# A change to a kernel

A Trainium2 kernel in raw Bass. Each change is traced through the code before it is run; then its result is given, and at the end why.

## The inputs

From the reference program:

~~~python
D_MODEL = 1024
BATCH = 1
SEQ = 512
DEPTH = 1
DEC_BATCH = 8
DEC_SEQ = 8
PAST_LEN = 4096
PAGE_SIZE = 128
MIX_WIDTH = D_MODEL
SGU_WIDTH = MIX_WIDTH // 2
CONV_WIDTH = MIX_WIDTH - SGU_WIDTH
SGU_HEADS = 4
SGU_HEAD_DIM = SGU_WIDTH // SGU_HEADS
CHUNK = 128
CONV_K = 31
MEM_TOKENS = 256
X_HEADS = 4
X_HEAD_DIM = D_MODEL // X_HEADS
FFN_DIM = 4 * D_MODEL
IN_COLS = 2 * SGU_WIDTH + 2 * CONV_WIDTH
EPS = 1e-6
kernel_name = 'hymba_sgu_conformer_macaron_decoder_step'
_drawn_inputs = setup_inputs
def setup_inputs(seed: int = 0) -> dict:
    key = jax.random.key(seed)
    ks = iter(jax.random.split(key, 48))
    def nrm(shape, scale):
        return jax.random.normal(next(ks), shape, jnp.float32) * scale
    def gain(shape):
        return 1.0 + nrm(shape, 0.02)
    L = DEPTH
    d = D_MODEL
    return {
        'x_prompt': nrm((BATCH, SEQ, d), 1.0),
        'x_sample': nrm((DEC_BATCH, DEC_SEQ, d), 1.0),
        'mem_prompt': nrm((BATCH, MEM_TOKENS, d), 1.0),
        'cache_mem_k': nrm((L, DEC_BATCH, MEM_TOKENS, X_HEADS, X_HEAD_DIM), 1.0),
        'cache_mem_v': nrm((L, DEC_BATCH, MEM_TOKENS, X_HEADS, X_HEAD_DIM), 1.0),
        'state_conv': nrm((L, DEC_BATCH, CONV_K - 1, CONV_WIDTH), 0.5),
        'ffn1_g_pre': gain((L, d)),
        'ffn1_w_gate': nrm((L, d, FFN_DIM), d ** -0.5),
        'ffn1_w_up': nrm((L, d, FFN_DIM), d ** -0.5),
        'ffn1_w_down': nrm((L, FFN_DIM, d), FFN_DIM ** -0.5),
        'ffn1_g_post': gain((L, d)),
        'mix_g_pre': gain((L, d)),
        'mix_w_in': nrm((L, d, IN_COLS), d ** -0.5),
        'sgu_ln_g': gain((L, SGU_WIDTH)),
        'sgu_ln_b': nrm((L, SGU_WIDTH), 0.02),
        'sgu_w_s': nrm((L, SGU_HEADS, CHUNK, CHUNK), CHUNK ** -0.5),
        'sgu_b_s': 1.0 + nrm((L, SGU_HEADS, CHUNK), 0.02),
        'conv_w': nrm((L, CONV_K, CONV_WIDTH), CONV_K ** -0.5),
        'conv_b': nrm((L, CONV_WIDTH), 0.02),
        'conv_ln_g': gain((L, CONV_WIDTH)),
        'conv_ln_b': nrm((L, CONV_WIDTH), 0.02),
        'mix_w_out': nrm((L, MIX_WIDTH, d), MIX_WIDTH ** -0.5),
        'mix_g_post': gain((L, d)),
        'mem_g': gain((L, d)),
        'xattn_g_pre': gain((L, d)),
        'xattn_w_q': nrm((L, d, X_HEADS * X_HEAD_DIM), d ** -0.5),
        'xattn_w_k': nrm((L, d, X_HEADS * X_HEAD_DIM), d ** -0.5),
        'xattn_w_v': nrm((L, d, X_HEADS * X_HEAD_DIM), d ** -0.5),
        'xattn_w_o': nrm((L, X_HEADS * X_HEAD_DIM, d), (X_HEADS * X_HEAD_DIM) ** -0.5),
        'xattn_g_post': gain((L, d)),
        'ffn2_g_pre': gain((L, d)),
        'ffn2_w_gate': nrm((L, d, FFN_DIM), d ** -0.5),
        'ffn2_w_up': nrm((L, d, FFN_DIM), d ** -0.5),
        'ffn2_w_down': nrm((L, FFN_DIM, d), FFN_DIM ** -0.5),
        'ffn2_g_post': gain((L, d)),
    }
def setup_inputs(seed=0):
    import zlib
    import numpy as np
    out = dict(_drawn_inputs(seed))
    spreads = {}
    factors = {'ffn1_g_pre': 3.885,
     'ffn1_g_post': 5.909,
     'sgu_ln_g': 8.091,
     'sgu_ln_b': 8.57,
     'sgu_b_s': 4.702,
     'conv_b': 4.197,
     'conv_ln_g': 7.084,
     'conv_ln_b': 8.0,
     'mix_g_post': 4.064,
     'mem_g': 2.911,
     'xattn_g_pre': 4.992,
     'xattn_g_post': 18.973,
     'ffn2_g_pre': 28.985,
     'ffn2_g_post': 47.087}
    for name, (base, spread) in spreads.items():
        noise = np.random.default_rng([zlib.crc32(name.encode()), seed]).standard_normal(out[name].shape)
        drawn = base * np.exp(spread * noise) if base else spread * noise
        out[name] = __import__('jax').numpy.asarray(drawn.astype(out[name].dtype))
    for name, factor in factors.items():
        out[name] = (out[name] * factor).astype(out[name].dtype)
    return out
~~~

## The kernel

This version passes the check below. Parts that the changes do not touch are left out, as marked.

~~~python
from contextlib import ExitStack
import concourse.bass as bass
from concourse import mybir
F32 = mybir.dt.float32
F32R = mybir.dt.float32r
ACT = mybir.ActivationFunctionType
ALU = mybir.AluOpType
AX_X = mybir.AxisListType.X
ds = bass.ds
PARTS = 2
PDT = F32R
PRODUCTS = [(0, 0), (0, 1), (1, 0)]
P = 128
D = 1024
KT = D // P
FFN = 4096
SEQ = 512
NB = 8
DEC = 8
T = SEQ + NB * DEC
HALF = T // 2
FOLD = T // 4
BLOCKS = FFN // D
MEM = 256
MT = MEM // P
HEADS = 4
SGW = 512
CW = 512
CT = CW // P
TAPS = 31
LEFT = TAPS - 1
GLU_S = LEFT + SEQ
GLU_W = GLU_S + NB * (LEFT + DEC)
EPS = 1e-6
TT = 5
JOBS_PER_BLOCK = 3 * KT
SLABS_PER_BLOCK = JOBS_PER_BLOCK // 2
GROUPS = 8
KH = KT // 2
RAW = 2
P1, P5, P6, P2, P7, P4, P3 = range(7)
def token_tile(i):
    return i * P, (P if i < 4 else NB * DEC)
class Plan:
# ... lines 45 to 47 left out
        self.aux = {}
        self.base = {}
    def job_run(self, name, count):
        self.base[name] = (self.jobs, self.n)
        self.jobs += count
        self.n += count
    def use(self, *names):
        for name in names:
            self.aux[name] = (len(self.aux), self.n)
            self.n += 1
def make_plan():
# ... lines 59 to 67 stand in the diff
    pl.job_run("sv0", 1)
    pl.job_run("sv1", 1)
    pl.use("vt0")
# ... lines 71 to 81 left out
    pl.job_run("v0", 4)
    pl.use("cmean", "sg0", "sg1", "cvar", "sg2", "sg3")
    pl.job_run("v4", 4)
    pl.use("ktok0", "ktok1")
    pl.job_run("out", 8)
    pl.use("post2", "vtok0", "vtok1", "glup", "glus", "pre3")
    pl.job_run("q", 8)
    for i in range(4):
        pl.use(f"sc{i}")
        for b in (2 * i, 2 * i + 1):
            pl.use(f"kta{b}", f"ktb{b}")
# ... lines 93 to 102 left out
def build(nc, a, out):
    pl = make_plan()
# ... lines 105 to 113 left out
    with ctx:
# ... lines 115 to 141 left out
        osm = sb("osm", [P, CW])
        gsm = sb("gsm", [P, CT, NB * DEC])
# ... lines 144 to 151 left out
        raw = sb("raw", [P, RAW, KT, 256])
        rr = views("region_r", [("R", [P, T], F32), ("acc", [P, T], F32)], [("part", [P, 4, HALF], F32)])
        rw = views("region_w", [("wp", [P, 2, PARTS, KT, P], PDT), ("kT", [P, KT, MEM], F32), ("vtok", [P, MT, D], F32)],
# ... lines 155 to 161 stand in the diff
        ra = views("region_a", [("nb", [P, 7, PARTS, KH, HALF], PDT)], [("n", [P, PARTS, KT, T], PDT)],
# ... lines 163 to 168 stand in the diff
                   [("a3", [P, above], F32), ("kring", [P, 3, MT, D], F32)],
                   [("a4", [P, above], F32), ("ytok", [P, TT, D], F32)])
        rm = views("region_mid", [("mid", [P, PARTS, KT, T], PDT)],
# ... lines 172 to 180 left out
        nb, n, pT, kts, vx, vT, ktok = (ra[k] for k in ("nb", "n", "pT", "kts", "vx", "vT", "ktok"))
        mid, prob, k3, qs = rm["mid"], rm["prob"], rm["k3"], rm["qs"]
# ... lines 183 to 185 left out
        xin, memraw, sv, glu, kring, ytok = (ra[k] for k in ("xin", "memraw", "sv", "glu", "kring", "ytok"))
        sq, sil, psm, os_ = (rt[k] for k in ("sq", "sil", "psm", "os"))
# ... lines 188 to 191 left out
        STAGE = {"ffn1": 0, "ffn2": 1}
# ... lines 193 to 198 left out
        B11, B12, B21, B22 = f[:, k1, t1], f[:, k1, t2], f[:, k2, t1], f[:, k2, t2]
        ROOTS = {"plain": (1.0, 0), "half": (4.0, 1), "query": (float(D // HEADS), 2)}
        GAINS = ["ffn1_g_pre", "ffn1_g_post", "mix_g_pre", "mix_g_post", "mem_g", "xattn_g_pre",
                 "xattn_g_post", "ffn2_g_pre", "ffn2_g_post"]
# ... lines 203 to 208 stand in the diff
        loaded = [sem(f"loaded{i}") for i in range(RAW)]
        whi, wlo = sem("whi"), sem("wlo")
# ... lines 211 to 218 left out
        mem_sq, mem_rt, mem_rs, mem_n = (sem(x) for x in ("mem_sq", "mem_rt", "mem_rs", "mem_n"))
        gate_out, gate_scaled, k_stored, v_stored = (sem(x) for x in ("gate_out", "gate_scaled", "k_stored", "v_stored"))
        normed, turned_b, b_hi, b_lo = sem("normed"), sem("turned_b"), sem("b_hi"), sem("b_lo")
# ... lines 222 to 225 left out
        p1_copied, p6_copied, p7_copied, c22_done = (sem(x) for x in ("p1_copied", "p6_copied", "p7_copied", "c22_done"))
        c21_silu, c11_silu, c22_silu = (sem(x) for x in ("c21_silu", "c11_silu", "c22_silu"))
# ... lines 228 to 234 stand in the diff
                sums[f"{s}{i}"] = made
        sums["cmean"] = {"summed": sem("cmean_summed")}
# ... lines 237 to 247 stand in the diff
        taps_scaled, taps_added = sem("taps_scaled"), sem("taps_added")
        mx_ready, rs_ready, p_ready = sem("mx_ready"), sem("rs_ready"), sem("p_ready")
# ... lines 250 to 252 left out
        vs_used, gs_ready = sem("vs_used"), sem("gs_ready")
        stored, y_stored = sem("stored"), sem("y_stored")
        y_turned, y_out_a, y_out_v = (sem(x) for x in ("y_turned", "y_out_a", "y_out_v"))
        def slot(u):
            return slots[u % 4]
# ... lines 258 to 261 left out
        def aux(name):
            return slot(pl.aux[name][1])
        def flat(s):
            return s[:, :, :].rearrange("p a b -> p (a b)")
        def eight(s):
            return flat(s).rearrange("p (t c) -> p t c", c=P)
# ... lines 268 to 275 left out
        def wait_aux(eng, name):
            eng.wait_ge(filled, pl.aux[name][0] + 1)
        def wait_slot(pe, u, plus=0):
            if u >= 4:
                pe.wait_ge(slot_free[u % 4], u // 4 + plus)
        def wait_use_freed(eng, u):
            eng.wait_ge(slot_free[u % 4], u // 4 + 1)
        def wait_freed(eng, name):
            wait_use_freed(eng, pl.aux[name][1])
        def free(ins, u):
            ins.then_inc(slot_free[u % 4], 1)
        def free_aux(ins, name):
            free(ins, pl.aux[name][1])
# ... lines 289 to 307 left out
        def prepared(J):
            return J - sum(j < J for j in KV) - sum(j < J for j in WINOGRAD)
        def two_before(J):
            J -= 2
            while is_kv(J):
                J -= 2
            return J
# ... lines 315 to 422 left out
        def _(pool):
# ... lines 424 to 466 left out
            pool.dma_start(cv_p[0, 0, :, :], sv[:, 3]).then_inc(stored, 16)
            pool.dma_start(cv_s.rearrange("l b s c -> (l b s) c"), sv[0:NB * DEC, 4]).then_inc(stored, 16)
            for name, dst, rows, done in (("ktok", mem_k_o, ktok, k_stored), ("vtok", mem_v_o, vtok, v_stored)):
                for t in range(MT):
                    wait_freed(pool, f"{name}{t}")
                pool.dma_start(dst.rearrange("l b (t p) h d -> p (l b t) (h d)", p=P), rows[:, :, :]).then_inc(done, 16)
            wait_freed(pool, "glup")
            pool.dma_start(cs_p[0, 0, :, :], osm[64:64 + LEFT, :]).then_inc(stored, 16)
# ... lines 475 to 482 stand in the diff
                else:
                    wait_aux(pool, f"ktb{b - 4}")
                dst = kring[:, b % 4] if b % 4 < 3 else k3[:, :, :]
                pool.dma_start(dst, ck[b].rearrange("(t p) d -> p t d", p=P)).then_inc(ld_k[b % 4], 16)
# ... lines 487 to 500 left out
        def _(act):
            def prepare(J, b=0, products=None):
                if isinstance(b, int):
                    J, b = J + JOBS_PER_BLOCK * b, 0
                if is_kv(J) or J >= pl.jobs:
                    return
                s = J // 2
# ... lines 508 to 516 stand in the diff
                if not is_kv(J):
                    prepare(two_behind(J))
                elif name == "v4" and i >= 2:
                    prepare(J + 2)
                act.wait_ge(job_done, J + 1)
                src = slot(u)[:, 0, 0:cols] if cols else slot(u)[:, :, 0:HALF]
                free(nc.scalar.activation(dst if cols else halves(dst), src, ACT.Copy), u)
            def square(name, t, src):
                if t >= 2:
# ... lines 526 to 536 stand in the diff
                act.wait_ge(spread, NORMS.index(name) + 1)
                nc.scalar.activation(R[:, 0:HALF], spread_of(name, 0), ACT.Copy)
                free_aux(nc.scalar.activation(R[:, HALF:T], spread_of(name, 1), ACT.Copy), name)
# ... lines 540 to 543 left out
            def pre_norm(post, pre, g, job, kind="plain", dst=n):
# ... lines 545 to 562 stand in the diff
            def ffn(name, post, beside=None):
                J0, u0 = pl.base[name]
                def b_high(dst, src):
                    nc.scalar.activation(dst, src, ACT.Copy).then_inc(b_hi, 1)
# ... lines 567 to 578 stand in the diff
                        act.wait_ge(job_done, J0 + 4)
                        high(e, sil[:, e])
                def second_pair():
                    for k, (dst, src) in enumerate(((P5, B11), (P7, B12), (P6, B22))):
                        act.wait_ge(turned_b, 4 * STAGE[name] + k + 1)
                        b_high(nb[:, dst, 0], src)
                    for e in range(2):
                        prepare(J0 + 6 + e)
                        act.wait_ge(job_done, J0 + 4 + e + 1)
# ... lines 588 to 654 left out
                def groups(g0, b):
                    for g in range(g0, GROUPS):
                        last, after_up = g == GROUPS - 1, g % 2 == 0 and g > g0
# ... lines 658 to 704 left out
                with act.Fori(1, BLOCKS - 1) as b:
# ... lines 706 to 720 stand in the diff
                act.dma_start(graw[row:row + rows, :], src).then_inc(ld_small, 16)
# ... lines 722 to 737 left out
            def memory_roots():
                act.wait_ge(ld_mem, 16)
                for t in range(MT):
                    if t:
                        act.wait_ge(mem_sq, t)
                    nc.scalar.activation(memjunk, memraw[:, t], ACT.Square, accum_out=mss[:, t:t + 1]).then_inc(mem_sq, 1)
# ... lines 744 to 755 stand in the diff
                prepare(pl.base["glu0"][0] + 4 + e)
            for r in range(2):
# ... lines 758 to 760 left out
                for ct in range(CT):
                    dst = glu[:, ct, GLU_S + 38 * 4 * r:GLU_S + 38 * 4 * (r + 1)].rearrange("p (b k) -> p b k", b=4)[:, :, 0:LEFT]
# ... lines 763 to 768 stand in the diff
                    if ct == 0:
                        wait_freed(act, "state0")
                        wait_freed(act, "state1")
                    if ct >= 2:
                        act.wait_ge(taps_added, ct - 1)
# ... lines 774 to 842 left out
            for t in range(CT):
                act.wait_ge(act_b, t + 1)
                nc.scalar.activation(mid[:, 0, 4 + t], f[:, 4 + t], ACT.Copy).then_inc(mid_hi, 1)
# ... lines 846 to 849 left out
            def rows_turned(name, rows):
                for t in range(MT):
# ... lines 852 to 879 stand in the diff
                                     f[:, t, SEQ:T].rearrange("p (g b k) -> p g b k", g=2, b=4), ACT.Copy).then_inc(qs_ready, 1)
# ... lines 881 to 938 left out
            nc.scalar.activation(ytok[0:NB * DEC, 4], flat(aux("y4"))[0:NB * DEC, :], ACT.Copy).then_inc(y_out_a, 1)
        @block.vector
        def _(dve):
            V = nc.vector
            def prepare(J, b=0):
                if isinstance(b, int):
                    J, b = J + JOBS_PER_BLOCK * b, 0
                if is_kv(J) or J >= pl.jobs:
# ... lines 947 to 954 stand in the diff
                dve.wait_ge(*normed_to(name, "squared", t + 1))
                if t > 1:
                    dve.wait_ge(*normed_to(name, "added", t - 1))
                V.tensor_tensor(acc[:, :], sq[:, 0] if t == 1 else acc[:, :], sq[:, t % 2], ALU.add)\
                    .then_inc(sums[name]["added"], 1)
# ... lines 960 to 978 stand in the diff
                                               op0=ALU.mult, op1=ALU.mult).then_inc(sums[post]["scaled"], 1)
                    if 1 <= t <= KT:
                        dve.wait_ge(*normed_to(post, "scaled", t))
                        V.tensor_tensor(h[:, t - 1], h[:, t - 1], f[:, t - 1], ALU.add).then_inc(sums[post]["done"], 1)
# ... lines 983 to 990 stand in the diff
            def scale_gate(name, e):
                dve.wait_ge(gate_out, GATE0[name] + e + 1)
                V.tensor_tensor(sil[:, e], sil[:, e], R[:, :], ALU.mult).then_inc(gate_scaled, 1)
            def ffn(name, post, g_pre, beside=None):
                J0, u0 = pl.base[name]
                def b_low(k, dst, src):
                    dve.wait_ge(b_hi, 8 * STAGE[name] + k + 1)
                    V.tensor_tensor(dst[:, 1], src, dst[:, 0].bitcast(F32), ALU.subtract).then_inc(b_lo, 1)
# ... lines 999 to 1001 left out
                def multiply(i, e):
                    dve.wait_ge(job_done, J0 + i + 1)
                    free(V.tensor_tensor(halves(sil[:, e]), slot(u0 + i)[:, :, 0:HALF], halves(sil[:, e]), ALU.mult), u0 + i)
                def first_pair():
# ... lines 1006 to 1008 left out
                    for t in range(KT):
                        V.scalar_tensor_tensor(out=f[:, t], in0=h[:, t], scalar=gain[g_pre][t], in1=R[:, :],
# ... lines 1011 to 1024 stand in the diff
                        prepare(J0 + 4 + e)
# ... lines 1026 to 1028 left out
                def second_pair():
                    base = 4 * STAGE[name]
                    dve.wait_ge(b_lo, 8 * STAGE[name] + 4)
                    V.tensor_tensor(B11, B11, B12, ALU.subtract).then_inc(turned_b, 1)
# ... lines 1033 to 1126 left out
                def groups(g0, b):
                    for g in range(g0, GROUPS):
                        last, after_up = g == GROUPS - 1, g % 2 == 0 and g > g0
# ... lines 1130 to 1193 left out
                    down(b)
                last = BLOCKS - 1
# ... lines 1196 to 1203 stand in the diff
                o, m = token_tile(i)
                wait_aux(dve, f"x{i}")
                free_aux(V.tensor_copy(h[:, :, o:o + m], eight(aux(f"x{i}"))[:, :, 0:m]), f"x{i}")
            for i in range(TT):
# ... lines 1208 to 1215 stand in the diff
                dve.wait_ge(mem_rt, 1)
                V.reciprocal(mss, mss).then_inc(mem_rs, 1)
                dve.wait_ge(mem_rs, 1)
# ... lines 1219 to 1230 stand in the diff
                ct = 2 * g + e
                src = slot(u + 2 + e)
                dve.wait_ge(gate_scaled, GATE0[f"glu{g}"] + e + 1)
                dve.wait_ge(job_done, J + 2 + e + 1)
# ... lines 1235 to 1237 left out
                dst = glu[:, ct, GLU_S:GLU_W].rearrange("p (b k) -> p b k", b=NB)[:, :, LEFT:LEFT + DEC]
# ... lines 1239 to 1244 left out
            def conv(pair, beside):
                for e in range(2):
                    wait_use_freed(dve, pl.base[f"glu{pair}"][1] + 2 + e)
                for k in range(TAPS):
                    for step in beside.get(k, ()):
                        step()
                    done = 2 * (pair * TAPS + k)
                    for e in range(2):
                        ct = 2 * pair + e
                        w = convw[:, ct, k:k + 1]
                        dst, src = f[:, 4 + ct, 0:SEQ], glu[:, ct, k:k + SEQ]
# ... lines 1256 to 1317 left out
            for t in range(CT):
                ins = V.scalar_tensor_tensor(out=halves(f[:, 4 + t]), in0=aux("cmean")[:, :, 0:HALF], scalar=-1.0 / CW,
# ... lines 1320 to 1345 left out
            wait_freed(dve, "cvar")
# ... lines 1347 to 1350 left out
            for t in range(CT):
                dve.wait_ge(mid_hi, HI0["mix"] + 4 + t + 1)
                V.tensor_tensor(mid[:, 1, 4 + t], f[:, 4 + t], mid[:, 0, 4 + t].bitcast(F32), ALU.subtract)\
# ... lines 1354 to 1368 stand in the diff
                free_aux(V.tensor_copy(kts[:, b % 2, :, P:2 * P], eight(aux(f"ktb{b}"))), f"ktb{b}")
            def sample_scores(b):
# ... lines 1371 to 1413 left out
            dve.wait_ge(mid_hi, HI0["att"] + KT + 1)
            for g in range(2):
# ... lines 1416 to 1422 stand in the diff
            for i in (1, 3):
                dve.wait_ge(y_turned, 4 + i + 1)
                V.tensor_copy(ytok[:, i, 512:D], aux(f"y{i}")[:, 1, :]).then_inc(y_out_v, 1)
        @block.tensor
        def _(pe):
# ... lines 1428 to 1434 stand in the diff
            def start_job(name, i, b=0):
                J, u = pl.base[name][0] + i, pl.base[name][1] + i
                wait_slot(pe, u, 6 * b)
                pe.wait_ge(wlo, prepared(J) + 1 + b * KT)
                return J, u
            def job(name, i, X, need=None, b=0):
                J, u = start_job(name, i, b)
                for kt in range(KT):
                    if need:
                        need(kt)
                    job_products(J, u, X, kt)
# ... lines 1446 to 1455 left out
            def half_of(tile):
                return lambda part, kt, half: tile[:, part, kt, half * HALF:(half + 1) * HALF]
# ... lines 1458 to 1460 left out
            def turn(name, tiles):
                wait_slot(pe, pl.aux[name][1])
                for dst, src in tiles:
                    m = src.shape[0]
                    ins = pe.transpose(dst, src, ident[0:m, 0:m])
                ins.then_inc(filled, 1)
# ... lines 1467 to 1477 left out
            def sum_tile(name, t, count, src):
                if t == 0:
                    wait_slot(pe, pl.aux[name][1])
                if name == "cmean":
                    for half in range(2):
                        ins = pe.matmul(aux(name)[:, half, 0:HALF], ones[:, :], src[:, half * HALF:(half + 1) * HALF],
                                        start=t == 0, stop=t == count - 1)
                else:
                    ins = fold_in(name, src, t == 0, t == count - 1)
                if t < count - 1:
# ... lines 1488 to 1519 stand in the diff
                def operand(xi, kt, half):
                    k = kt % KH
# ... lines 1522 to 1566 left out
                def block_of(g0, b):
# ... lines 1568 to 1586 left out
                    first = start_job(name, 16, b)
# ... lines 1588 to 1591 left out
                    second = start_job(name, 17, b)
                    down_part(*second, range(0, 6))
                    down_part(*first, range(6, 8))
                    down_part(*second, range(6, 8))
# ... lines 1596 to 1607 stand in the diff
            for i in range(TT):
# ... lines 1609 to 1616 left out
            turn("convw", [(eight(aux("convw"))[:, ct, 0:TAPS], cwraw[:, ct * P:(ct + 1) * P]) for ct in range(CT)])
            pe.wait_ge(ld_ws, 16)
# ... lines 1619 to 1631 stand in the diff
                o, m = token_tile(i)
                pieces.append((flat(aux("rcol"))[0:m, i * P:(i + 1) * P], R[:, o:o + m]))
            wait_freed(pe, "pre2")
            turn("rcol", pieces)
            wait_freed(pe, "mem0")
            wait_freed(pe, "mem1")
# ... lines 1638 to 1673 left out
            for t in range(CT):
                pe.wait_ge(*normed_to("cvar", "squared", t + 1))
                sum_tile("cvar", t, CT, sq[:, t % 2])
# ... lines 1677 to 1697 stand in the diff
            def sample_scores(b):
# ... lines 1699 to 1763 left out
            for half in range(2):
                for kt in range(KT):
                    if half == 0:
                        wait_freed(pe, f"pv{kt}")
                    elif kt == 0:
# ... lines 1769 to 1775 stand in the diff
                job("o", i, half_of(mid))
            sum_squares("post3")
# ... lines 1778 to 1781 left out
            for kt in range(KT):
                pe.wait_ge(*normed_to("post4", "done", kt + 1))
# ... lines 1784 to 1815 left out
~~~

## The check

Each version is built for the chip and then run in the instruction-level simulator with its race detector on. The run must end, and the outputs must be finite and agree with the reference within bounds. A version can fail by a data race, a semaphore race, a deadlock, NaN or inf, wrong values, a read of memory that it has not written, or a refusal by the build. The simulator fills memory that was never written with NaN and refuses most reads of bytes that still belong to an earlier tile. The race detector takes semaphore waits and drains, with what follows from them, as order. Queue order serves between TensorE's matmuls and transposes, except in the row-tile case below; on another engine it does not order a compute instruction's write after an earlier compute instruction's read, whatever the distance. It also counts as data races, when nothing orders them, two engines on one PSUM bank and 32-partition quadrant, reads included; two matmuls from different row tiles of one tiling mode into one bank and quadrant; and two Pool instructions in which different Q7 cores both read or both write the same 16 partitions, the cores being counted from each operand's start partition. A wait on an engine's compute instruction covers its earlier compute instructions. Most reads of SBUF or PSUM bytes last written under another tensor's name are refused, padding included.

## Change 1, to the kernel above

~~~diff
--- before.py
+++ after.py
@@ -59,9 +59,9 @@
     pl = Plan()
     pl.use("x0", "x1", "gains", "x2", "x3", "x4", "convw", "spatial", "pre1")
     pl.job_run("ffn1", BLOCKS * JOBS_PER_BLOCK)
-    pl.use("post1", "mem0", "mem1", "pre2")
+    pl.use("post1", "pre2")
     pl.job_run("glu0", 4)
-    pl.use("state0", "state1")
+    pl.use("state0", "state1", "mem0", "mem1")
     pl.job_run("glu1", 4)
     pl.use("rcol")
     pl.job_run("k0", 2)
@@ -155,7 +155,8 @@
                    [("wu", [P, 7, PARTS, KH, P], PDT), ("q13", [P, 2, KH, P], F32)],
                    [("wp_", [P, 2, PARTS, KT, P], PDT), ("b12", [P, PARTS, KH, HALF], PDT)],
                    [("wpv", [P, 2, PARTS, KT, P], PDT), ("v5", [P, MT, D], F32)],
-                   [("wp__", [P, 2, PARTS, KT, P], PDT), ("kT_", [P, KT, MEM], F32), ("memT", [P, KT, MEM], F32)])
+                   [("wp__", [P, 2, PARTS, KT, P], PDT), ("kT_", [P, KT, MEM], F32), ("memT", [P, KT, MEM], F32)],
+                   [("wpx", [P, 2, PARTS, KT, P], PDT), ("mix_x", [P, PARTS, KT, P], PDT)])
         R, acc, part = (rr[k] for k in ("R", "acc", "part"))
         wp, kT, vtok, wu, q13, b12, memT, v5 = (rw[k] for k in ("wp", "kT", "vtok", "wu", "q13", "b12", "memT", "v5"))
         above = PARTS * KT * T
@@ -163,6 +164,8 @@
                    [("pT", [P, 8, SEQ], F32), ("kts", [P, 2, KT, MEM], F32)],
                    [("pT_", [P, 8, SEQ], F32), ("vx", [P, 2, MT, D], F32)],
                    [("vT", [P, KT, MEM], F32), ("ktok", [P, MT, D], F32)],
+                   [("xb", [P, 5 * PARTS * KH * HALF], PDT), ("ffn_x", [P, PARTS, KT, P], PDT)],
+                   [("xc", [P, above], PDT), ("q_x", [P, PARTS, KT, P], PDT)],
                    [("a0", [P, above], F32), ("xin", [P, TT, D], F32)],
                    [("a1", [P, above], F32), ("sv", [P, TT, SGW], F32), ("glu", [P, CT, GLU_W], F32)],
                    [("a2", [P, above], F32), ("memraw", [P, MT, D], F32)],
@@ -203,6 +206,27 @@
         gain = {name: [gvec[:, 8 * i + t:8 * i + t + 1] for t in range(KT)] for i, name in enumerate(GAINS)}
         CV0 = 8 * len(GAINS)
         convb, clg, clb = ([gvec[:, CV0 + 4 * i + t:CV0 + 4 * i + t + 1] for t in range(CT)] for i in range(3))
+        NORMED = {"ffn1": ra["ffn_x"], "glu0": rw["mix_x"], "q": ra["q_x"], "ffn2": ra["ffn_x"]}
+        def weights(J):
+            for name, place in NORMED.items():
+                i = J - pl.base[name][0]
+                if i in (1, 3):
+                    return place
+                if i == 2:
+                    return wp[:, 1]
+            return wp[:, J % 2]
+        def last_user(J):
+            for name in NORMED:
+                i = J - pl.base[name][0]
+                if i == 1 or name == "ffn1" and i in (0, 2):
+                    return None
+                if i == 2:
+                    return J - 3
+                if i == 4:
+                    return J - 4
+                if i == 5:
+                    return J - 3
+            return two_before(J)
         slot_free = [sem(f"slot_free{i}") for i in range(4)]
         job_done = sem("job_done")
         filled = sem("filled")
@@ -228,7 +252,7 @@
         c21_mul, c11_mul, c22_mul = (sem(x) for x in ("c21_mul", "c11_mul", "c22_mul"))
         gated, mid_hi, mid_ready = sem("gated"), sem("mid_hi"), sem("mid_ready")
         sums = {}
-        for s, parts in (("pre", ("squared", "recip", "added", "summed", "hi", "ready")),
+        for s, parts in (("pre", ("squared", "recip", "summed", "hi", "ready")),
                          ("post", ("squared", "recip", "added", "scaled", "done"))):
             made = {x: sem(f"{s}_{x}") for x in parts}
             for i in range(1, 5):
@@ -237,11 +261,11 @@
         sums["cvar"] = {x: sem(f"cvar_{x}") for x in ("squared", "recip", "summed")}
         NORMS = ("pre1", "post1", "pre2", "cvar", "post2", "pre3", "post3", "pre4", "post4")
         rooted, spread = sem("rooted"), sem("spread")
-        PER_NORM = {"squared": KT, "recip": 1, "summed": 3, "hi": KT, "ready": KT, "scaled": KT, "done": KT}
+        PER_NORM = {"squared": KT, "recip": 1, "summed": KT - 1, "hi": KT, "ready": KT, "scaled": KT, "done": KT}
         def normed_to(s, x, count):
             if s[0] != "p":
                 return sums[s][x], count
-            each = (4 if s.startswith("pre") else KT - 2) if x == "added" else PER_NORM[x]
+            each = KT - 2 if x == "added" else PER_NORM[x]
             return sums[s][x], (int(s[-1]) - 1) * each + count
         sv_st, sv_mv, sv_rt, sv_rs, sv_n, sv_b = (sem(x) for x in ("sv_st", "sv_mv", "sv_rt", "sv_rs", "sv_n", "sv_b"))
         conv_step, cc_ready, cn_ready, act_b = (sem(x) for x in ("conv_step", "cc_ready", "cn_ready", "act_b"))
@@ -475,8 +499,10 @@
             wait_freed(pool, "glus")
             pool.dma_start(cs_s[0, :, LEFT - DEC:LEFT, :], osm[0:NB * DEC, :]).then_inc(stored, 16)
             pool.wait_ge(stored, 16 * 5)
-            for b in range(NB):
-                if b < 3:
+            for b in (1, 2, 0, 3, 4, 5, 6, 7):
+                if b == 0:
+                    pool.wait_ge(job_done, pl.base["q"][0] + 4)
+                elif b < 3:
                     pool.wait_ge(job_done, pl.base["out"][0] + 1)
                 elif b == 3:
                     pool.wait_ge(job_done, pl.base["out"][0] + 8)
@@ -508,9 +534,9 @@
                 act.wait_ge(loaded[s % RAW], 16 * (s // RAW + 1) + b * 16 * SLABS_PER_BLOCK // RAW)
                 if products:
                     act.wait_ge(*products)
-                elif J >= 2:
-                    act.wait_ge(job_done, two_before(J) + 1 + b * JOBS_PER_BLOCK)
-                nc.scalar.activation(wp[:, J % 2, 0], raw[:, s % RAW, :, (J % 2) * P:(J % 2 + 1) * P], ACT.Copy)\
+                elif last_user(J) is not None:
+                    act.wait_ge(job_done, last_user(J) + 1 + b * JOBS_PER_BLOCK)
+                nc.scalar.activation(weights(J)[:, 0], raw[:, s % RAW, :, (J % 2) * P:(J % 2 + 1) * P], ACT.Copy)\
                     .then_inc(whi, 1)
             def copy_job(name, i, dst, cols=None):
                 J, u = pl.base[name][0] + i, pl.base[name][1] + i
@@ -526,11 +552,13 @@
                     act.wait_ge(*normed_to(name, "added", max(t - 2, 1)))
                 nc.scalar.activation(sq[:, t % 2] if src.ndim == 2 else halves(sq[:, t % 2]), src, ACT.Square)\
                     .then_inc(sums[name]["squared"], 1)
-            def root(name, n_features, kind="plain"):
+            def root(name, n_features, kind="plain", beside=None):
                 k, col = ROOTS[kind]
                 wait_aux(act, name)
                 nc.scalar.activation(folded[:, :], aux(name)[:, 0, 0:FOLD], ACT.Sqrt, scale=k / n_features,
                                      bias=epst[:, col:col + 1]).then_inc(rooted, 1)
+                if beside:
+                    beside()
                 if name != "cvar":
                     root_spread(name)
             def root_spread(name):
@@ -545,18 +573,17 @@
                 for t in range(KT):
                     if post:
                         act.wait_ge(*normed_to(post, "done", t + 1))
-                    elif t in (0, 3):
-                        prepare(t // 3)
+                    elif t in (0, 2, 4):
+                        prepare(t // 2)
                     nc.scalar.activation(dst[:, 0, t], h[:, t], ACT.Copy, scale=gain[g][t]).then_inc(sums[pre]["hi"], 1)
                     if t >= 2:
-                        act.wait_ge(*normed_to(pre, "added", t // 2))
+                        act.wait_ge(*normed_to(pre, "summed", t - 1))
                     nc.scalar.activation(sq[:, t % 2], h[:, t], ACT.Square).then_inc(sums[pre]["squared"], 1)
-                prepare(pl.base[job][0] + 2)
-                root(pre, D, kind)
+                root(pre, D, kind, lambda: prepare(pl.base[job][0] + 3))
             def gates(name, i, func, ahead=False):
                 J, u = pl.base[name][0] + i, pl.base[name][1] + i
                 for e in range(2):
-                    if e or not ahead:
+                    if not ahead:
                         prepare(J + e + 2)
                     wait_use_freed(act, u + e)
                     nc.scalar.activation(sil[:, e], sil[:, e], func).then_inc(gate_out, 1)
@@ -567,12 +594,13 @@
                 def high(tile, src):
                     nc.scalar.activation(mid[:, 0, tile], src, ACT.Copy).then_inc(mid_hi, 1)
                 def first_pair():
+                    act.wait_ge(normed, KT * STAGE[name] + KH)
+                    b_high(nb[:, P2, 0], B21)
+                    b_high(nb[:, P3, 0], B22)
                     gates(name, 0, ACT.Silu, True)
                     act.wait_ge(normed, KT * (STAGE[name] + 1))
                     b_high(nb[:, P1, 0], B11)
                     b_high(b12[:, 0], B12)
-                    b_high(nb[:, P2, 0], B21)
-                    b_high(nb[:, P3, 0], B22)
                     for e in range(2):
                         prepare(J0 + e + 4)
                         wait_use_freed(act, u0 + 2 + e)
@@ -706,15 +734,19 @@
                     groups(0, b)
                     down(b)
                 groups(0, BLOCKS - 1)
+                behind = J0 + BLOCKS * JOBS_PER_BLOCK
                 for i in range(KT):
-                    prepare(J0 + 16 + i + 2, BLOCKS - 1)
+                    if i < KT - 1:
+                        prepare(J0 + 16 + i + 2, BLOCKS - 1)
                     wait_use_freed(act, u0 + (BLOCKS - 1) * JOBS_PER_BLOCK + 16 + i)
                     square(post, i, f[:, i])
                     if i == 0:
                         warm(ACT.Sqrt)
+                    if i == KT - 2:
+                        prepare(behind + 1)
                     if beside and i == 4:
                         beside()
-                root(post, D, "half")
+                root(post, D, "half", lambda: prepare(behind + 2))
             act.wait_ge(eps_set, 3)
             warm(ACT.Copy)
             for row, rows, src in VECTORS[:6]:
@@ -744,12 +776,6 @@
                 act.wait_ge(mem_sq, MT)
                 nc.scalar.activation(mss, mss, ACT.Sqrt, scale=1.0 / D, bias=epst[:, 0:1]).then_inc(mem_rt, 1)
             ffn("ffn1", "post1", memory_roots)
-            for t in range(MT):
-                wait_aux(act, f"mem{t}")
-                for kt in range(KT):
-                    ins = nc.scalar.activation(memT[:, kt, t * P:(t + 1) * P], eight(aux(f"mem{t}"))[:, kt, :], ACT.Copy,
-                                               scale=gain["mem_g"][kt])
-                free_aux(ins, f"mem{t}")
             pre_norm("post1", "pre2", "mix_g_pre", "glu0")
             gates("glu0", 0, ACT.Sigmoid, True)
             for e in range(2):
@@ -763,6 +789,12 @@
                     src = aux(f"state{r}")[:, 0, ct * P:ct * P + 120].rearrange("p (b k) -> p b k", b=4)
                     ins = nc.scalar.activation(dst, src, ACT.Copy)
                 free_aux(ins, f"state{r}")
+            for t in range(MT):
+                wait_aux(act, f"mem{t}")
+                for kt in range(KT):
+                    ins = nc.scalar.activation(memT[:, kt, t * P:(t + 1) * P], eight(aux(f"mem{t}"))[:, kt, :], ACT.Copy,
+                                               scale=gain["mem_g"][kt])
+                free_aux(ins, f"mem{t}")
             def scale_windows(ct, first, last):
                 if first == 1:
                     wait_use_freed(act, pl.base[f"glu{ct // 2}"][1] + 2 + ct % 2)
@@ -852,28 +884,39 @@
                     wait_aux(act, f"{name}{t}")
                     free_aux(nc.scalar.activation(rows[:, t], flat(aux(f"{name}{t}")), ACT.Copy), f"{name}{t}")
             rows_turned("ktok", ktok)
-            def project(job, post):
+            def project(job, post, beside=None):
+                behind = pl.base[job][0] + KT
                 for t in range(KT):
                     J, u = pl.base[job][0] + t, pl.base[job][1] + t
-                    prepare(J + 2)
+                    if t < KT - 1:
+                        prepare(J + 2)
                     act.wait_ge(job_done, J + 1)
                     square(post, t, slot(u)[:, :, 0:HALF])
                     if t == 0:
                         warm(ACT.Sqrt)
                     free(nc.scalar.activation(halves(f[:, t]), slot(u)[:, :, 0:HALF], ACT.Copy), u)
-                root(post, D)
-            project("out", "post2")
-            rows_turned("vtok", vtok)
-            wait_aux(act, "glup")
-            free_aux(nc.scalar.activation(osm[64:64 + LEFT, :], aux("glup")[0:LEFT, 0, :], ACT.Copy), "glup")
-            wait_aux(act, "glus")
-            free_aux(nc.scalar.activation(osm[0:NB * DEC, :], aux("glus")[0:NB * DEC, 0, :], ACT.Copy), "glus")
+                    if t == KT - 2:
+                        if job == "out":
+                            act.wait_ge(stored, 16 * 3)
+                        prepare(behind + 1)
+                def before_spread():
+                    prepare(behind + 2)
+                    if beside:
+                        beside()
+                root(post, D, beside=before_spread)
+            def rows_of_mix():
+                rows_turned("vtok", vtok)
+                wait_aux(act, "glup")
+                free_aux(nc.scalar.activation(osm[64:64 + LEFT, :], aux("glup")[0:LEFT, 0, :], ACT.Copy), "glup")
+                wait_aux(act, "glus")
+                free_aux(nc.scalar.activation(osm[0:NB * DEC, :], aux("glus")[0:NB * DEC, 0, :], ACT.Copy), "glus")
+            project("out", "post2", rows_of_mix)
             act.wait_ge(k_stored, 16)
             pre_norm("post2", "pre3", "xattn_g_pre", "q", "query")
             warm(ACT.Exp)
             act.wait_ge(qs_zero, 1)
             for t in range(KT):
-                if t:
+                if t >= 2:
                     prepare(pl.base["q"][0] + t + 2)
                 wait_use_freed(act, pl.base["q"][1] + t)
                 nc.scalar.activation(qs[:, t].rearrange("p g (b c) -> p g b c", b=4)[:, :, :, 0:DEC],
@@ -947,8 +990,8 @@
                     return
                 s = J // 2
                 dve.wait_ge(whi, prepared(J) + 1 + b * KT)
-                V.tensor_tensor(wp[:, J % 2, 1], raw[:, s % RAW, :, (J % 2) * P:(J % 2 + 1) * P],
-                                wp[:, J % 2, 0].bitcast(F32), ALU.subtract).then_inc(wlo, 1)
+                V.tensor_tensor(weights(J)[:, 1], raw[:, s % RAW, :, (J % 2) * P:(J % 2 + 1) * P],
+                                weights(J)[:, 0].bitcast(F32), ALU.subtract).then_inc(wlo, 1)
             def add_square(name, t):
                 if t == 0 or t == KT - 1:
                     return
@@ -960,19 +1003,15 @@
             def reciprocal(name):
                 dve.wait_ge(rooted, NORMS.index(name) + 1)
                 V.reciprocal(folded[:, :], folded[:, :]).then_inc(sums[name]["recip"], 1)
-                if name != "cvar":
-                    wait_freed(dve, name)
             def low_part(pre, g, t, dst=n):
                 dve.wait_ge(*normed_to(pre, "hi", t + 1))
                 V.scalar_tensor_tensor(out=dst[:, 1, t], in0=h[:, t], scalar=gain[g][t], in1=dst[:, 0, t].bitcast(F32),
                                        op0=ALU.mult, op1=ALU.subtract).then_inc(sums[pre]["ready"], 1)
-                if t % 2:
-                    dve.wait_ge(*normed_to(pre, "squared", t + 1))
-                    if t > 1:
-                        dve.wait_ge(*normed_to(pre, "summed", t // 2))
-                    V.tensor_tensor(acc[:, :], sq[:, 0], sq[:, 1], ALU.add).then_inc(sums[pre]["added"], 1)
-            def post_norm(post, g, pre=None, gpre=None, dst=n):
+            def post_norm(post, g, pre=None, gpre=None, dst=n, behind=None):
                 reciprocal(post)
+                if behind:
+                    prepare(pl.base[behind][0] + 2)
+                wait_freed(dve, post)
                 for t in range(KT + 2):
                     if t < KT:
                         V.scalar_tensor_tensor(out=f[:, t], in0=f[:, t], scalar=gain[g][t], in1=R[:, :],
@@ -983,8 +1022,9 @@
                     if pre and t >= 2:
                         low_part(pre, gpre, t - 2, dst)
             def pre_sum(pre, job):
-                prepare(pl.base[job][0] + 2)
                 reciprocal(pre)
+                prepare(pl.base[job][0] + 3)
+                wait_freed(dve, pre)
             def take_scaled(dst, J, u):
                 dve.wait_ge(job_done, J + 1)
                 free(V.tensor_tensor(halves(dst), slot(u)[:, :, 0:HALF], halves(R[:, :]), ALU.mult), u)
@@ -1011,14 +1051,13 @@
                                                op0=ALU.mult, op1=ALU.mult).then_inc(normed, 1)
                     take_scaled(sil[:, 0], J0, u0)
                     take_scaled(sil[:, 1], J0 + 1, u0 + 1)
-                    prepare(J0 + 3)
+                    dve.wait_ge(normed, KT * (STAGE[name] + 1))
+                    b_low(0, nb[:, P2], B21)
+                    b_low(1, nb[:, P3], B22)
                     for e in range(2):
                         scale_gate(name, e)
-                    dve.wait_ge(normed, KT * (STAGE[name] + 1))
-                    b_low(0, nb[:, P1], B11)
-                    b_low(1, b12, B12)
-                    b_low(2, nb[:, P2], B21)
-                    b_low(3, nb[:, P3], B22)
+                    b_low(2, nb[:, P1], B11)
+                    b_low(3, b12, B12)
                     for e in range(2):
                         dve.wait_ge(gate_scaled, GATE0[name] + e + 1)
                         multiply(2 + e, e)
@@ -1196,8 +1235,11 @@
                 groups(0, last)
                 for i in range(KT):
                     take_down(i, last)
-                    prepare(J0 + 16 + i + 2, last)
+                    if i < KT - 1:
+                        prepare(J0 + 16 + i + 2, last)
                     add_square(post, i)
+                    if i == KT - 2:
+                        prepare(J0 + BLOCKS * JOBS_PER_BLOCK + 1)
                     if beside and i == 5:
                         beside()
             for i in (1, 3):
@@ -1208,8 +1250,8 @@
                 wait_freed(dve, f"x{i}")
             wait_freed(dve, "gains")
             for t in range(KT):
-                if t in (0, 3):
-                    prepare(t // 3)
+                if t in (0, 2, 4):
+                    prepare(t // 2)
                 low_part("pre1", "ffn1_g_pre", t, mid)
             pre_sum("pre1", "ffn1")
             def memory_rows():
@@ -1219,12 +1261,12 @@
                 for t in range(MT):
                     V.tensor_scalar(memraw[:, t], memraw[:, t], mss[:, t:t + 1], None, ALU.mult).then_inc(mem_n, 1)
             ffn("ffn1", "post1", "ffn1_g_pre", memory_rows)
-            post_norm("post1", "ffn1_g_post", "pre2", "mix_g_pre")
+            post_norm("post1", "ffn1_g_post", "pre2", "mix_g_pre", behind="glu0")
             pre_sum("pre2", "glu0")
             def glu_gate(g, e):
                 J, u = pl.base[f"glu{g}"]
                 take_scaled(sil[:, e], J + e, u + e)
-                if g or e:
+                if g:
                     prepare(J + e + 2)
             def glu_value(g, e):
                 J, u = pl.base[f"glu{g}"]
@@ -1354,15 +1396,18 @@
                     .then_inc(mid_ready, 1)
             def project(job, post):
                 for t in range(KT):
-                    prepare(pl.base[job][0] + t + 2)
+                    if t < KT - 1:
+                        prepare(pl.base[job][0] + t + 2)
                     add_square(post, t)
+                    if t == KT - 2:
+                        prepare(pl.base[job][0] + KT + 1)
             project("out", "post2")
-            post_norm("post2", "mix_g_post", "pre3", "xattn_g_pre")
+            post_norm("post2", "mix_g_post", "pre3", "xattn_g_pre", behind="q")
             pre_sum("pre3", "q")
             for t in range(KT):
                 J, u = pl.base["q"]
                 take_scaled(f[:, t], J + t, u + t)
-                if t:
+                if t >= 2:
                     prepare(J + t + 2)
             def keys_turned(b):
                 wait_aux(dve, f"ktb{b}")
@@ -1416,7 +1461,7 @@
                 ins = V.tensor_tensor(sample_out(1, g), turned_out(g), sample_out(0, g).bitcast(F32), ALU.subtract)
             free_aux(ins, "pvt")
             project("o", "post3")
-            post_norm("post3", "xattn_g_post", "pre4", "ffn2_g_pre", mid)
+            post_norm("post3", "xattn_g_post", "pre4", "ffn2_g_pre", mid, "ffn2")
             pre_sum("pre4", "ffn2")
             ffn("ffn2", "post4", "ffn2_g_pre")
             post_norm("post4", "ffn2_g_post")
@@ -1428,7 +1473,7 @@
             def job_products(J, u, X, kt):
                 for k, (wi, xi) in enumerate(PRODUCTS):
                     for half in range(2):
-                        ins = pe.matmul(slot(u)[:, half, 0:HALF], wp[:, J % 2, wi, kt], X(xi, kt, half),
+                        ins = pe.matmul(slot(u)[:, half, 0:HALF], weights(J)[:, wi, kt], X(xi, kt, half),
                                         start=kt == 0 and k == 0, stop=kt == KT - 1 and k == len(PRODUCTS) - 1)
                 if kt == KT - 1:
                     ins.then_inc(job_done, 1)
@@ -1488,32 +1533,39 @@
                     ins.then_inc(sums[name]["summed"], 1)
                 else:
                     ins.then_inc(filled, 1)
-            def sum_squares(name):
+            def sum_squares(name, first=None, second=None):
                 wait_slot(pe, pl.aux[name][1])
                 pe.wait_ge(*normed_to(name, "added", KT - 2))
                 fold_in(name, acc, True, False)
+                if first:
+                    first()
                 pe.wait_ge(*normed_to(name, "squared", KT))
                 fold_in(name, sq[:, (KT - 1) % 2], False, True).then_inc(filled, 1)
+                if second:
+                    second()
                 spread_out(name)
             def jobs_normed(name, pre, count, src=n):
                 J, u = pl.base[name]
-                for t in range(KT + 2):
-                    if t in (0, 2):
-                        wait_slot(pe, u + t // 2)
+                def part(i, t):
                     if t == 0:
-                        pe.wait_ge(wlo, prepared(J) + 1)
+                        wait_slot(pe, u + i)
+                        pe.wait_ge(wlo, prepared(J + i) + 1)
+                    job_products(J + i, u + i, half_of(src), t)
+                for t in range(KT + 1):
                     if t < KT:
                         pe.wait_ge(*normed_to(pre, "ready", t + 1))
-                        job_products(J, u, half_of(src), t)
-                    if t >= 2 and t % 2 == 0:
-                        pe.wait_ge(*normed_to(pre, "added", t // 2))
-                        sum_tile(pre, t // 2 - 1, KT // 2, acc)
-                    if t == 2:
-                        pe.wait_ge(wlo, prepared(J + 1) + 1)
-                    if t >= 2:
-                        job_products(J + 1, u + 1, half_of(src), t - 2)
+                        part(0, t)
+                    if t:
+                        pe.wait_ge(*normed_to(pre, "squared", t))
+                        sum_tile(pre, t - 1, KT, sq[:, (t - 1) % 2])
+                        part(1, t - 1)
+                    if t >= 4:
+                        part(2, t - 4)
+                part(2, KT - 3)
                 spread_out(pre)
-                for i in range(2, count):
+                part(2, KT - 2)
+                part(2, KT - 1)
+                for i in range(3, count):
                     job(name, i, half_of(src))
             def ffn(name, pre):
                 J0, u0 = pl.base[name]
@@ -1596,12 +1648,14 @@
                     for i in range(2, KT):
                         job(name, 16 + i, half_of(mid), b=b)
                 jobs_normed(name, pre, 4, mid)
-                pe.wait_ge(b_lo, 8 * STAGE[name] + 4)
+                def operand_ready(kt):
+                    if kt in (0, KH):
+                        pe.wait_ge(b_lo, 8 * STAGE[name] + (4 if kt else 2))
                 for i in range(4, 8):
-                    job(name, i, operand)
+                    job(name, i, operand, operand_ready if i == 4 else None)
                 pe.wait_ge(b_lo, 8 * STAGE[name] + 8)
                 block_of(4, 0)
-                with pe.Fori(1, BLOCKS) as b:
+                for b in range(1, BLOCKS):
                     block_of(0, b)
             pe.wait_ge(id_set, 2)
             pe.wait_ge(const_set, 1)
@@ -1619,13 +1673,13 @@
             turn("spatial", [(eight(aux("spatial"))[:, hd, :], wsr[:, hd, :]) for hd in range(4)])
             ffn("ffn1", "pre1")
             sum_squares("post1")
-            for t in range(MT):
-                pe.wait_ge(mem_n, t + 1)
-                turn(f"mem{t}", [(eight(aux(f"mem{t}"))[:, kt, :], memraw[:, t, kt * P:(kt + 1) * P]) for kt in range(KT)])
             jobs_normed("glu0", "pre2", 4)
             pe.wait_ge(ld_st, 16)
             for r in range(2):
                 turn(f"state{r}", [(eight(aux(f"state{r}"))[:, ct, 0:120], straw[:, r, ct * P:(ct + 1) * P]) for ct in range(CT)])
+            for t in range(MT):
+                pe.wait_ge(mem_n, t + 1)
+                turn(f"mem{t}", [(eight(aux(f"mem{t}"))[:, kt, :], memraw[:, t, kt * P:(kt + 1) * P]) for kt in range(KT)])
             jobs("glu1", half_of(n), None, 4)
             pieces = []
             for i in range(TT):
@@ -1677,21 +1731,24 @@
             spatial((2, 3))
             spread_out("cvar")
             memory_jobs("v4", 4)
-            def turn_rows(name, src):
-                for t in range(MT):
-                    turn(f"{name}{t}", [(eight(aux(f"{name}{t}"))[:, ft, :], src[:, ft, t * P:(t + 1) * P]) for ft in range(KT)])
-            turn_rows("ktok", kT)
+            def turn_row(name, src, t):
+                turn(f"{name}{t}", [(eight(aux(f"{name}{t}"))[:, ft, :], src[:, ft, t * P:(t + 1) * P]) for ft in range(KT)])
+            for t in range(MT):
+                turn_row("ktok", kT, t)
             jobs("out", half_of(mid), lambda kt: pe.wait_ge(mid_ready, MID0["mix"] + kt + 1))
-            sum_squares("post2")
-            for e in range(2):
-                wait_use_freed(pe, pl.base["v4"][1] + e)
-                wait_use_freed(pe, pl.base["v4"][1] + 2 + e)
-            turn_rows("vtok", vT)
-            for e in range(4):
-                wait_use_freed(pe, pl.base["glu1"][1] + e)
-            turn("glup", [(aux("glup")[0:LEFT, 0, ct * P:(ct + 1) * P], glu[:, ct, SEQ:SEQ + LEFT]) for ct in range(CT)])
-            pe.wait_ge(gs_ready, 1)
-            turn("glus", [(aux("glus")[0:NB * DEC, 0, ct * P:(ct + 1) * P], gsm[:, ct, :]) for ct in range(CT)])
+            def first_rows():
+                for e in range(2):
+                    wait_use_freed(pe, pl.base["v4"][1] + e)
+                    wait_use_freed(pe, pl.base["v4"][1] + 2 + e)
+                turn_row("vtok", vT, 0)
+            def other_rows():
+                turn_row("vtok", vT, 1)
+                for e in range(4):
+                    wait_use_freed(pe, pl.base["glu1"][1] + e)
+                turn("glup", [(aux("glup")[0:LEFT, 0, ct * P:(ct + 1) * P], glu[:, ct, SEQ:SEQ + LEFT]) for ct in range(CT)])
+                pe.wait_ge(gs_ready, 1)
+                turn("glus", [(aux("glus")[0:NB * DEC, 0, ct * P:(ct + 1) * P], gsm[:, ct, :]) for ct in range(CT)])
+            sum_squares("post2", first_rows, other_rows)
             jobs_normed("q", "pre3", KT)
             for e in range(4):
                 wait_use_freed(pe, pl.base["q"][1] + 4 + e)
@@ -1769,7 +1826,7 @@
                         turn_samples()
                         wait_freed(pe, "pvt")
                     for k, (wi, xi) in enumerate(PRODUCTS):
-                        ins = pe.matmul(slot(u)[:, half, 0:HALF], wp[:, J % 2, wi, kt], mid[:, xi, kt, half * HALF:(half + 1) * HALF],
+                        ins = pe.matmul(slot(u)[:, half, 0:HALF], weights(J)[:, wi, kt], mid[:, xi, kt, half * HALF:(half + 1) * HALF],
                                         start=kt == 0 and k == 0, stop=kt == KT - 1 and k == len(PRODUCTS) - 1)
             ins.then_inc(job_done, 1)
             for i in range(1, KT):
~~~

### Trace

1. Hunks in order, no judgement.
- Plan: `mem0`, `mem1` move from before `pre2` to after `state1`.
- Views: `mix_x` in region_w; `ffn_x` and `q_x` in region_a.
- `weights(J)` and `last_user(J)`: places and reuse waits of the split weights.
- `sums`: `pre_added` goes; `summed` per norm 3 -> 7.
- Pool: key loads in order 1, 2, 0, 3..7; b == 0 waits for `q`+4.
- ACT `prepare`, `root(..., beside)`, `pre_norm`, `gates`, `first_pair`, last down pass, memT copies, `project`, `rows_of_mix`: weights come earlier, copies move.
- DVE: matching prepares, low parts, `post_norm(behind)`.
- PE: `weights(J)`, `sum_squares(first, second)`, `jobs_normed` with three jobs interleaved, `operand_ready`, unrolled blocks, mem turns later, `turn_row`, `first_rows`, `other_rows`.

2. Space and overlap of the new views, per partition. One `[P, PARTS, KT, P]` tile is 2*8*128*4 = 8192 B.
- `mix_x` follows 16384 B: 16384..24576, over `kT`, `wu` and `b12`.
- `ffn_x` follows 5*2*4*288*4 = 46080 B: 46080..54272, inside nb slot 5, which is P4. P3 (slot 6) starts at 55296 and P2 (slot 3) ends at 36864, so both are clear.
- `q_x` starts at 36864 and ends at 45056, exactly `kring[0]`, and lies over `sv` (36864..47104).
- Regions do not grow: nb already takes 64512 B, and `wu` takes 28672 B.

3. Does `q_x` overwrite live `sv`? ACT writes it at t == 6 of `out`, behind `act.wait_ge(stored, 16 * 3)`. The printed DMAs reading `sv` are `cv_p` and `cv_s`; `cs_p` waits for `glup` to be freed, which ACT does later. The pool's `16 * 5` total implies one more DMA in unprinted lines. On what is printed, the three increments are the hidden one and these two. The PE readers of `sv` precede `out` on the queue and `job_done` covers them.

4. Does the load of key tile 0 hit `q_x`? Its `if` now waits `job_done >= base(q)+4`, so q jobs 1 and 3, its readers, are complete. `ld_k[b % 4]` still carries one load at a time: b = 0 and 4 keep their order, as do 1/5, 2/6 and 3/7.

5. `ffn_x` against `xin` (36864..57344): ACT writes job 1's weights at t == 2, after reading whole rows of `h`, which need every x turned. For ffn2, `kring` tiles are last read before job `o` 6. `mix_x` is first written at i == 6 of the last down pass, after `wait_use_freed` for that job; all `wu` and `b12` reads precede it on the PE.

6. Reuse table for glu0, base 96: job 96 waits 94 on wp 0; 97 waits none on `mix_x`; 98 waits 95 on wp 1; 99 waits 97; 100 waits 96; 101 waits 98. Each names the true last user. Prepare order on ACT is 96, 97 (i = 6), 98 (post root), 99 (pre root), then 100. DVE uses the same order, so `whi`/`wlo` counts match.

7. `jobs_normed`: `summed` gets 7 increments from t = 0..6 and the eighth sum increments `filled`. ACT at t = 2 waits summed 1, at t = 7 summed 6. PE's sum of tile 0 needs ready 2, made after hi 2, and squared 1, so no cycle appears. Job 2 waits its slot at t = 4; for ffn1 that slot was `spatial`'s, whose release is in lines left out.

8. `first_pair` waits `normed >= KT*STAGE + KH` and then reads B21, B22 = `f[:, k2, ...]`. Is k2 the first four tiles? Its definition is left out. `operand_ready` treats kt < 4 as fed by those two operands, which agrees with that reading, but nothing printed proves it. No weight is put on this.

9. The mem move: plan order is state0, state1, mem0, mem1; PE turns in that order and ACT consumes in that order. `memraw` (36864..45056) lies over `sv`, whose jobs come later in the plan. Index and turn order agree here, which matters because `wait_aux` counts `filled` by plan index.

10. The same test on post2. The plan still has `pl.use("post2", "vtok0", "vtok1", "glup", "glus", "pre3")`. Call post2's index k; `wait_aux(act, "post2")` is `filled >= k + 1`. The PE now runs `sum_squares("post2", first_rows, other_rows)`:
- `fold_in(name, acc, True, False)`, no increment;
- `first()`: `turn_row("vtok", vT, 0)`, whose `turn` ends in `ins.then_inc(filled, 1)`, so `filled` becomes k + 1;
- then `pe.wait_ge(squared, KT)` and `fold_in(...).then_inc(filled, 1)`, making k + 2.

11. Could something else hold ACT back? `root` does `wait_aux(act, name)` and then a Sqrt reading `aux(name)[:, 0, 0:FOLD]`. Before it, ACT issues the last square, whose increment is what lets the PE do the final fold, and one copy. No wait on the final fold lies between. `vtok0`'s turn needs its slot, last used by out job 5, and the v4 releases; neither depends on post2's sum, so its increment comes before the fold on every schedule. The PE completes matmuls in order, which makes the early increment certain.

12. The consequence: ACT's read of post2's PSUM bank and the PE's last accumulating write into it have no order. Both touch the same bank and quadrants. The Trainium skill's PSUM page says a TensorE write beside a ScalarE read of one bank and quadrant raises a collision. The values may also lack the eighth tile's squares. Waits for `vtok0` (k + 2) stay sufficient, since its turn is then complete.

13. The other callers, `post1`, `post3` and the printed part for `post4`, pass no `first`; their increment order stays in plan order. `second` runs after the fold, so `vtok1`, `glup`, `glus` keep theirs.

14. Weighing: the memory overlaps close by their waits. The swapped `filled` increments do not close, and they occur whatever the timing. A race on the post2 accumulator is expected as the first report; wrong values would come only behind it. Step 8, if it were bad, would be a race as well. The forecast is a data race.

Verdict before the run: it fails with a data race (chance of passing: 5 in 100).

### Result

The version failed with a data race.

~~~text
PsumBankConflict: PSUM bank conflict (core 0): Activation READ(slot0) and the earlier PE WRITE(slot0) both use PSUM bank 0, partitions 0-31, and nothing orders them: the earlier instruction is PE instruction #5811 and engine Activation is only synchronized with PE instructions through #5810.
Prior Instruction I-12102 :  PE Matmult wait:S[post_squared]>=16 out=[dt.float32@slot0_set:[[1024, 32], [1, 144]]] in=[dt.float32@sq_set+576:[[1152, 128], [1, 144]], dt.float32@ones_set:[[128, 128], [1, 32]]] start_tensor_calc=False stop_tensor_calc=True tile_size=(128, 32) tile_position=(0, 0) 
Current Instruction I-1842 : ACT Activation wait:S[filled]>=29 out=[dt.float32@folded_set:[[144, 128], [1, 144]]] in=[dt.float32@slot0_set:[[1024, 128], [1, 144]], dt.float32@epst_set:[[3, 128], [1, 1]], 0.0009765625, 0] func=ActivationFunctionType.Sqrt  update:S[rooted]++1
~~~

## Trying a fix

Steps 10 to 12 found it. With post2 at index 28, `S[filled]>=29` is met by the `vtok0` turn, PE #5810; the accumulating matmul #5811, still writing slot0, makes 30. The plan must list `vtok0` before `post2`, as the PE completes them.

~~~diff
--- before.py
+++ after.py
@@ -85,5 +85,5 @@
     pl.use("ktok0", "ktok1")
     pl.job_run("out", 8)
-    pl.use("post2", "vtok0", "vtok1", "glup", "glus", "pre3")
+    pl.use("vtok0", "post2", "vtok1", "glup", "glus", "pre3")
     pl.job_run("q", 8)
     for i in range(4):
~~~

`vtok0` then waits for 29 and `post2` for 30, the final fold. The swap also moves slots: `glus` now follows `vtok0`, freed inside `beside`, instead of `post2`, freed only after `beside` has consumed `glus`, which would have been a deadlock. `pre3` follows `post2`, already freed by then. Space is unchanged. The remaining risk is a later fault hidden in the query, attention or second FFN stages. Chance of passing: 83 in 100.

The patched version passed the check.

The pass confirms that `post2` now waits for its final fold; the patched version was not run on a chip. It cures the fault and keeps the change's overlap. The sum now opens in the slot of `out` job 5 instead of job 4. The sentence that matmul #5811 makes 30 is inexact: the message shows it writing partitions 0-31 with no update. The increment to 30 is on the instruction that the final `fold_in` returns, whose body is left out. The cause's "must list" is too strong: with the old plan line, issuing all the turns after `spread_out` and calling `rows_of_mix` after `root_spread` would also serve, without that overlap. Moving the turns alone would not: `glus` would still wait for the slot of `post2`. No other call passes `first`.

## Why change 1 failed

`wait_aux` counts completions on `filled` by plan position, so the plan has to follow the order in which the PE increments. That rule comes from the code. Before the change, `sum_squares("post2")` ended before any `vtok` turn.

A second rule decides the hidden fault: uses four apart in the plan share a slot, and `wait_slot` holds the later one until the earlier is freed. In the failing version `glus` comes four after `post2`. ACT frees `post2` only in `root_spread`, after `beside()` has waited for `glus`, and the PE turns `glus` before `spread_out`. That is a deadlock by the code, which no run showed. With the swap, `glus` follows `vtok0`, which `beside()` frees first.

The Trainium skill's PSUM page says that a TensorE write beside a ScalarE read of one bank and quadrant raises an error and can return wrong data. A chip is therefore exposed to the first fault too; not run.

The trace in hindsight. The forecast of a data race was right, and by the real cause. Steps 10 to 12 decided it: turn first, fold second, one shared count.

The trace followed `filled` but did not recount the slots of the `post2` group, so it missed the deadlock over `glus`. The forecast of the try found it.

The byte offsets and the reuse table for jobs 96 to 101 recount correctly. Step 3 rested on an unprinted `stored` increment, step 7 on an unprinted release of `spatial`, and step 8 on the unprinted k2. The patched version differs from the failing one only in the plan line, and its pass raises no objection to those three in the simulator. It settles nothing about the chip.

To carry over. When a change inserts an instruction that increments a shared counting semaphore between the start and the end of another producer's work, recount which increment each waiter's fixed number now names, and compare the issue order with the order in which the plan numbers them. Where the plan also deals out slots, check that the release of each slot's earlier user does not itself depend on a wait for the next user of that slot.
